# A change to a kernel

A Trainium2 kernel in raw Bass. Each change is traced through the code before it is run; then its result is given, and at the end why.

## The inputs

From the reference program:

~~~python
D_MODEL = 2048
BATCH = 1
SEQ = 512
DEPTH = 2
N_MEM = 256
Q_BLOCK = 128
RMS_EPS = 1e-6
NEG_INF = -1e30
MAX_POS_OFFSET = 1024
S5_WIDTH = 1024
S5_GROUP = 16
S5_GROUPS = S5_WIDTH // S5_GROUP
S5_STATE = 64
S5_DT_MIN = 1e-3
S5_DT_MAX = 1e-1
FOX_HEADS = 8
FOX_HEAD_DIM = 128
FOX_WIDTH = FOX_HEADS * FOX_HEAD_DIM
FOX_FORGET_BIAS = 2.0
MEM_HEADS = 4
MEM_HEAD_DIM = 128
MEM_WIDTH = MEM_HEADS * MEM_HEAD_DIM
MLA_HEADS = 8
MLA_Q_RANK = 512
MLA_KV_RANK = 512
MLA_NOPE = 128
MLA_ROPE = 64
MLA_V = 128
MLA_WIDTH = MLA_HEADS * MLA_V
ROPE_THETA = 10000.0
NSA_HEADS = 8
NSA_KV_GROUPS = 2
NSA_HEAD_DIM = 128
NSA_WIDTH = NSA_HEADS * NSA_HEAD_DIM
NSA_KV = NSA_KV_GROUPS * NSA_HEAD_DIM
NSA_CMP_LEN = 32
NSA_CMP_STRIDE = 16
NSA_CMP_HIDDEN = 256
NSA_SLC_BLOCK = 64
NSA_SLC_TOPK = 16
NSA_WINDOW = 512
FORCE_SCORE = 1e6
T5_BUCKETS = 32
T5_MAX_DIST = 1024
N_EVEN = (DEPTH + 1) // 2
N_ODD = DEPTH // 2
EVEN_IN = sum(EVEN_SPLITS)
ODD_IN = sum(ODD_SPLITS)
~~~

The reference program's inputs, by name, type and shape:

~~~text
x: float32 [1, 512, 2048]
mem: float32 [1, 256, 2048]
positions: int32 [1, 512]
norm_g: float32 [2, 2048]
mem_norm_g: float32 [2048]
final_norm_g: float32 [2048]
t5_table: float32 [32, 8]
w_out: float32 [2, 2560, 2048]
mem_w_kv: float32 [2, 2048, 1024]
even_w_in: float32 [1, 2048, 7176]
s5_lam_re: float32 [1, 64, 64]
s5_lam_im: float32 [1, 64, 64]
s5_log_dt: float32 [1, 64]
s5_b_re: float32 [1, 64, 64, 16]
s5_b_im: float32 [1, 64, 64, 16]
s5_c_re: float32 [1, 64, 16, 64]
s5_c_im: float32 [1, 64, 16, 64]
s5_d: float32 [1, 64, 16]
s5_w_glu: float32 [1, 1024, 1024]
fox_b_f: float32 [1, 8]
odd_w_in: float32 [1, 2048, 6744]
mla_g_cq: float32 [1, 512]
mla_g_ckv: float32 [1, 512]
mla_w_uq: float32 [1, 512, 1536]
mla_w_ukv: float32 [1, 512, 2048]
nsa_cmp_pe: float32 [1, 2, 32, 128]
nsa_cmp_w1: float32 [1, 2, 4096, 256]
nsa_cmp_w2: float32 [1, 2, 256, 128]
~~~

## The kernel

This version passes the check below. Parts that the changes do not touch are left out, as marked.

~~~python
import numpy as np
import math
from contextlib import ExitStack
import concourse.bass as bass
from concourse import mybir
F32 = mybir.dt.float32
F32R = mybir.dt.float32r
I32 = mybir.dt.int32
BF16 = mybir.dt.bfloat16
ACT = mybir.ActivationFunctionType
ALU = mybir.AluOpType
AX = mybir.AxisListType.X
ds = bass.ds
P = 128
D = 2048
T = 512
# ... lines 17 to 20 left out
EVEN_IN = 7176
# ... lines 22 to 24 left out
KM = MIX // P
# ... lines 26 to 28 left out
COLS = 512
def const_inputs():
    half = 32
# ... lines 32 to 38 left out
    first = [float(np.argmax(bucket >= b)) for b in range(1, 32)]
    thr = np.tile(np.array([-1e30] + first, np.float32), 4).reshape(P, 1)
    return {"c_inv": inv.astype(np.float32), "c_sgn": sgn, "c_thr": thr}
def build(nc, a):
    x, mem = a["x"][0], a["mem"][0]
    out = a["out"][0]
    with ExitStack() as ctx:
        def sb(name, shape, dt=F32):
            return ctx.enter_context(nc.sbuf_tensor(name, shape, dt))
        def sem(name):
            return ctx.enter_context(nc.semaphore(name))
        def dram(name, shape, dt=F32):
            return nc.dram_tensor(name, shape, dt, kind="Internal").ap()
        yE = dram("yE", (EVEN_IN, T))
# ... lines 53 to 63 left out
        S = sb("S", [P, 16384])
# ... lines 65 to 69 left out
        PS = ctx.enter_context(nc.psum_tensor("PS", [P, 8, 512], F32))
# ... lines 71 to 74 left out
        banks_free = sem("banks_free")
# ... lines 76 to 111 left out
        OUT0A = job("OUT0A", a["w_out"][0][0:1024, :], 8, 4, mode="T", hi=0, lo=KM)
# ... lines 113 to 121 left out
        def sp_slot(sp, j, c, s, n, q, rounds, early, part0):
# ... lines 123 to 129 left out
            if j is O1 and isinstance(c, int) and c in (5, 6):
                for half in range(2):
                    sp.dma_start(wraw[:, q, :, 256 * half:256 * half + 256],
                                 j["w"][:, 2 * s:2 * s + 2, ds(3648 + 512 * half + 256 * (c - 5), 256)]).then_inc(w_loaded[q], 16)
# ... lines 134 to 184 left out
        def pe_slot(pe, j, c, s, n, q, free, bank=0):
# ... lines 186 to 324 left out
        def dve_var(dve, v):
            t = v["tiles"]
            dve.wait_ge(sq_done, [2, 6, 22, 38][v["k"]])
            if v["k"] >= 2:
                nc.vector.tensor_reduce(small[:, 0:4], sqp[:, :, :], AX, ALU.add).then_inc(sq_sum, 1)
                dve.wait_ge(sq_sum, v["k"] - 1)
            nc.vector.tensor_scalar(small[:, 4:4 + t], small[:, 0:t], 1.0 / D, EPS, ALU.mult, ALU.add).then_inc(rms_step, 1)
        def dve_rms(dve, v):
# ... lines 333 to 341 left out
            nc.vector.tensor_scalar(r1, r1, -0.5, 1.5, ALU.mult, ALU.add).then_inc(rms_step, 1)
# ... lines 343 to 470 left out
        def pool_prep_loads(pool):
            for i, n in enumerate(("s5_lam_re", "s5_lam_im")):
                pool.dma_start(pt[0:32, i, :], a[n][0].rearrange("(j e) p -> j (e p)", e=2)).then_inc(prep_in, 16)
            pool.dma_start(pt[0:32, 2, 0:2], a["s5_log_dt"][0].rearrange("(j e) -> j e", e=2)).then_inc(prep_in, 16)
            for i, n in enumerate(("s5_b_re", "s5_b_im")):
                pool.dma_start(bc[:, i, :, :], a[n][0].rearrange("g p c -> (g p) c").rearrange("(j q) c -> q j c", q=P)).then_inc(prep_in, 16)
            for i, n in enumerate(("s5_c_re", "s5_c_im")):
# ... lines 478 to 480 left out
        def pool_prep(pool):
            k = [0]
            pool.wait_ge(prep_in, 16 * 9)
            def ts(o, i, s1, s2, o1=ALU.mult, o2=ALU.add):
                link(nc.gpsimd.tensor_scalar(o, i, s1, s2, o1, o2))
            def tt(o, i, j_, op=ALU.mult):
                link(nc.gpsimd.tensor_tensor(o, i, j_, op))
# ... lines 488 to 491 left out
            def exp_parts(xx, kk, rr, q, two, twoi, t):
# ... lines 493 to 495 left out
                tt(rr, xx, t, ALU.add)
                ts(t, kk, 2.12194440e-4, None, ALU.mult, ALU.bypass)
                tt(rr, rr, t, ALU.add)
                ts(kk, kk, -127.0, 127.0, ALU.max, ALU.min)
                ts(twoi, kk, 127.0, 8388608.0, ALU.add, ALU.mult)
# ... lines 501 to 509 left out
            tt(t_(5, 2), t_(5, 2), t_(20, 2), ALU.add)
            dt = pt[R, 5, 0:2].unsqueeze(2).broadcast_to([32, 2, 64])
# ... lines 512 to 517 left out
            tt(t_(9), t_(9), t_(6), ALU.add)
            ts(t_(10), t_(9), 1.0, None, ALU.add, ALU.bypass)
            ts(t_(3), t_(8), 1.0 / TWO_PI, MAGIC)
            ts(t_(3), t_(3), MAGIC, None, ALU.subtract, ALU.bypass)
            for cst in (C1, C2, C3):
                ts(t_(6), t_(3), -cst, None, ALU.mult, ALU.bypass)
                tt(t_(8), t_(8), t_(6), ALU.add)
# ... lines 525 to 532 left out
            tt(t_(14), t_(14), t_(6), ALU.add)
# ... lines 534 to 538 left out
            ts(t_(18), t_(17), 1.0, None, ALU.add, ALU.bypass)
            tt(t_(18), t_(18), t_(9))
            tt(t_(18), t_(18), t_(17), ALU.add)
# ... lines 542 to 544 left out
            tt(t_(3), t_(3), t_(4), ALU.add)
# ... lines 546 to 550 left out
            ts(t_(16), t_(18), 1.0, None, ALU.add, ALU.bypass)
# ... lines 552 to 564 left out
        def pe_prep(pe, s):
            if s == 1:
                pe.wait_ge(prep, prep_all_n)
                pe.wait_ge(nt_lo, 2 * KD)
                for i, row in enumerate((10, 11, 12, 13, 21, 2, 16, 15)):
# ... lines 570 to 588 left out
        def pool_cprime(pool):
            pool.wait_ge(prepE, 9)
            pool.wait_ge(nt_pe, 2 * KD)
            f3 = [prm[:, 4 + i, :].unsqueeze(2).broadcast_to([P, 32, 16]) for i in range(2)]
# ... lines 593 to 602 left out
            nc.gpsimd.tensor_tensor(u2, u2, u3, ALU.add).then_inc(cprime, 1)
# ... lines 604 to 607 left out
        def pool_powers(pool):
# ... lines 609 to 612 left out
            pool.dma_start(dD, a["s5_d"][0].rearrange("(a g) c -> a (g c)", a=1).broadcast_to([32, 1024])).then_inc(prep_in, 16)
# ... lines 614 to 616 left out
            def tt(o, i, j_, op=ALU.mult):
                k[0] += 1
                nc.gpsimd.tensor_tensor(o, i, j_, op).then_inc(cprime, 1)
# ... lines 620 to 626 left out
            for n in (1, 2, 4):
                src, dst = slice(8 - n, 8), slice(8 - 2 * n, 8 - n)
                by = [pw[:, i, 8 - n, :].unsqueeze(1).broadcast_to([P, n, 32]) for i in range(2)]
# ... lines 630 to 635 left out
                tt(pw[:, 1, dst, :], pw[:, 1, dst, :], tmp, ALU.add)
# ... lines 637 to 640 left out
            tt(dD, dD, ident[96:128, 112:128].unsqueeze(1).broadcast_to([32, 64, 16]))
# ... lines 642 to 675 left out
        def dve_f(dve, m):
            j4 = slice(4 * m, 4 * m + 4)
            col = lambda k: prm[:, k, j4].unsqueeze(2).broadcast_to([P, 4, 64])
            time = timeS.unsqueeze(1).broadcast_to([P, 4, 64])
# ... lines 680 to 683 left out
            nc.vector.tensor_copy(magB[:, :, :, 1:64], mag8[:, j4].unsqueeze(1).unsqueeze(3).broadcast_to([P, 2, 4, 63])).then_inc(f_step, 1)
# ... lines 685 to 687 left out
            nc.vector.tensor_scalar(fS, fS, MAGIC, None, ALU.add).then_inc(f_step, 1)
# ... lines 689 to 695 left out
            nc.vector.tensor_tensor(fS, fS, gS, ALU.add).then_inc(f_step, 1)
            dve.wait_ge(f_step, n + 8)
            nc.vector.tensor_scalar(fS, fS, -0.4999999, 0.4999999, ALU.max, ALU.min).then_inc(f_step, 1)
        def act_tab(act, m):
# ... lines 700 to 705 left out
            nc.scalar.activation(cosS, cosS, ACT.Sin, scale=-TWO_PI, bias=half_pi).then_inc(tab_ok, 1)
        def dve_product(dve, step, n, out, cr, ci, k0, sign):
            by = [pw[:, i, k0:k0 + 8, 4 * n:4 * n + 4].rearrange("p k j -> p j k").unsqueeze(3).broadcast_to([P, 4, 8, 16]) for i in range(2)]
            tmp = tA.rearrange("p (j s c) -> p j s c", j=4, s=8), tB.rearrange("p (j s c) -> p j s c", j=4, s=8)
            cr, ci = [v.unsqueeze(2).broadcast_to([P, 4, 8, 16]) for v in (cr, ci)]
# ... lines 711 to 715 left out
            nc.vector.tensor_tensor(out[:, 0], out[:, 0], tmp[0], ALU.subtract if sign > 0 else ALU.add).then_inc(step, 1)
            dve.wait_ge(step, 6 * n + 4)
            if sign > 0:
                nc.vector.tensor_tensor(out[:, 1], out[:, 1], tmp[1], ALU.add).then_inc(step, 1)
# ... lines 720 to 733 left out
        def dve_k(dve, m):
# ... lines 735 to 739 left out
            nc.vector.tensor_tensor(KS[96:128, :, :], src[96:128, :, :], dD[:, 8 * m:8 * m + 8, :], ALU.add).then_inc(k_ev, 1)
        def dve_r(dve, m):
# ... lines 742 to 744 left out
            both = lambda v: v.unsqueeze(1).broadcast_to([P, 2, 4, 64])
# ... lines 746 to 752 left out
            nc.vector.tensor_tensor(R2[:, 0], A2[:, 0], B2[:, 1], ALU.add).then_inc(r_step, 1)
            nc.vector.tensor_tensor(R2[:, 1], A2[:, 1], B2[:, 0], ALU.subtract).then_inc(r_step, 1)
            dve.wait_ge(r_step, n + 4)
            nc.vector.tensor_tensor_scan(RS, magS, RS, 0.0, ALU.mult, ALU.add).then_inc(r_step, 1)
# ... lines 757 to 763 left out
            nc.vector.tensor_tensor(stS[:, 1, :, 1:65], A2[:, 1], B2[:, 0], ALU.add).then_inc(r_step, 1)
        def pe_set(pe, m):
# ... lines 766 to 769 left out
            for i in range(2):
                for j_ in range(4):
                    mm = nc.tensor.transpose(PS[:, 4 + i, j_ * P:j_ * P + P], BP[:, i, j_].rearrange("p s c -> p (s c)"), ident[:, :])
# ... lines 773 to 779 left out
        def pe_k(pe, m):
# ... lines 781 to 783 left out
            for j_ in range(4):
                for i in range(2):
                    mm = nc.tensor.matmul(PS[:, 7, 32 * j_:32 * j_ + 32], BP[:, i, j_].rearrange("p s c -> p (s c)"), exc[:, i, j_, :],
# ... lines 787 to 802 left out
        def pe_x(pe, m):
            pe.wait_ge(set_ev, 4 * (m + 1))
            for i in range(2):
                for j_ in range(4):
                    mm = nc.tensor.matmul(PS[:, 4 + i, j_ * P:j_ * P + P], WT[:, i, j_, :], US[:, 2 * j_:2 * j_ + 2, :], start=True, stop=True)
# ... lines 808 to 816 left out
        def pe_y(pe, m, half):
            if half == 0:
# ... lines 819 to 822 left out
            for j_ in (2 * half, 2 * half + 1):
                dst = [PS[0:64, 6 + e, j_ * P:j_ * P + P] for e in range(2)]
                for e in range(2):
                    nc.tensor.matmul(dst[e], US[:, 2 * j_ + e, :], MT[:, 2 * j_ + e, :], start=True, stop=False)
                for i in range(2):
                    for e in range(2):
                        q = slice(e * 64, e * 64 + 64)
                        mm = nc.tensor.matmul(dst[e], stS[q, i, j_, 0:64], WO[q, i, j_].rearrange("p s c -> p (s c)"), start=False, stop=(i == 1))
                        if i == 1 and j_ % 2 == 1:
                            mm.then_inc(y_pe, 1)
        def act_y(act, m, half):
            act.wait_ge(y_pe, 4 * m + 3 + half)
            if m:
                act.wait_ge(yt_pe, m)
            nc.scalar.activation(Yn.rearrange("p t (j e c) -> p j t e c", j=4, e=2)[:, :, :, half, :],
                                 PS[0:64, 6 + half, :].rearrange("p (j t c) -> p j t c", j=4, t=8), ACT.Copy).then_inc(yn_ev, 1)
# ... lines 839 to 890 left out
                if s == 6 and m < 7:
                    dve_bp(dve, m + 1)
            return hook
        zin, gelu_ok, zhi_ok, zlo_ok, zg_ok = sem("zin"), sem("gelu_ok"), sem("zhi_ok"), sem("zlo_ok"), sem("zg_ok")
        sig_ok, mixs = sem("sig_ok"), sem("mixs")
        fin_, fch = sem("f_in"), sem("fch")
# ... lines 897 to 903 stand in the diff
        def act_z(act, s):
            if s in (1, 3):
                k = 4 * (s // 2)
                if s == 1:
                    act.wait_ge(zin, 64)
                nc.scalar.activation(zS[:, k:k + 4, :], zS[:, k:k + 4, :], ACT.Gelu_apprx_tanh).then_inc(gelu_ok, 1)
# ... lines 910 to 933 left out
        def dve_glu(dve, c):
            for f in range(4):
# ... lines 936 to 941 left out
                nc.vector.tensor_tensor(yvS[k % 2], sgS[k % 2], gsS[:, k, :], ALU.mult).then_inc(mixs, 1)
                dve.wait_ge(mixs, 3 * k + 1)
                nc.vector.tensor_copy(A[:, k, :], yvS[k % 2]).then_inc(mixs, 1)
                dve.wait_ge(mixs, 3 * k + 2)
                nc.vector.tensor_tensor(A[:, KM + k, :], yvS[k % 2], A[:, k, :].bitcast(F32), ALU.subtract).then_inc(mixs, 1)
        def act_forget(act):
            act.wait_ge(fin_, 32)
            nc.scalar.activation(lnS, flS, ACT.Abs, bias=fb).then_inc(fch, 1)
# ... lines 950 to 952 left out
            nc.scalar.activation(lnS, lnS, ACT.Ln, bias=one_sb[0:8, 0:1]).then_inc(fch, 1)
        def dve_forget(dve):
            dve.wait_ge(fin_, 32)
            nc.vector.tensor_scalar(mnS, flS, fb, 0.0, ALU.add, ALU.min).then_inc(fch2, 1)
# ... lines 957 to 960 left out
            nc.vector.tensor_tensor_scan(mnS, one_sb[0:8, 0:1].broadcast_to([8, T]), mnS, 0.0, ALU.mult, ALU.add).then_inc(fch2, 1)
# ... lines 962 to 965 left out
        def dve_out(dve, j, c, h0):
            for t in range(4):
# ... lines 968 to 971 left out
                nc.vector.tensor_tensor(dst, PS[:, 4 * (c % 2) + t, :], dst, ALU.add).then_inc(banks_free, 1)
        S5C = 3
        maskneg = sb("maskneg", [P, P])
# ... lines 975 to 979 left out
        HEADS0, UNITS0 = 12, 48
# ... lines 981 to 984 left out
        class Att:
            def __init__(self, name, upp, units, tile0, n_heads, base, n_in, in_off, vt, scale):
                self.name, self.upp, self.units, self.tile0, self.heads = name, upp, units, tile0, n_heads
                self.pairs = n_heads // 2
                self.uph = upp // 2
                self.scale = scale
                self.vt = vt
                self.inp = [[s_tile(in_off + 512 * (n_in * r + i)) for i in range(n_in)] for r in range(2)]
                o = base
                nv = max(1, len(vt))
                self.v = [s_tile(o + 512 * nv * r, nv).rearrange("p (s j d) -> p s j d", s=nv, j=4) for r in range(2)]
                o += 1024 * nv
                self.p = [s_tile(o + 512 * r) for r in range(4)]
                o += 2048
                self.pt = [s_tile(o + 512 * r) for r in range(2)]
                o += 1024
                self.tmp = [s_tile(o + 512 * r) for r in range(2)]
                self.end = o + 1024
                self.b0 = HEADS0 // 2
                self.tile0 -= 2 * self.b0
                self.sc, self.mx, self.ex, self.rc, self.nr, self.tr, self.ev, self.pv = a_sc, a_mx, a_ex, a_rc, a_nr, a_tr, a_ev, a_pv
# ... lines 1006 to 1012 stand in the diff
            return b * k + c
        def known_negative(b, k, c):
            return isinstance(b, int) and b * k + c <= 0
        def wait(eng, s_, b, k, c):
            if not known_negative(b, k, c):
                eng.wait_ge(s_, b * k + c)
        SB = (0, 1, 4, 5)
        TB = (2, 6)
        OB = (3, 7)
        def unit(t, x):
            return t.units[x % t.uph]
        def pe_scores(pe, t, b, x):
            u = unit(t, x)
            r = (x // t.uph) % 2
            bank = PS[:, SB[x % 4], :]
            if x % t.uph == 0:
                pe.wait_ge(t.ld[r], b * t.ld_inc + (t.ld_inc * (1 - t.b0) + t.ld0))
            wait(pe, t.ex, b, t.upp, x - 3)
            u["score"](pe, bank, r, b, x)
        def dve_max(dve, t, b, x):
            u = unit(t, x)
            w, c = u["w"], x % 4
            bank = PS[:, SB[x % 4], 0:w]
            dve.wait_ge(t.sc, num(b, t.upp, x + 1))
# ... lines 1037 to 1043 stand in the diff
        def act_exp(act, t, b, x):
            u = unit(t, x)
            w, c = u["w"], x % 4
            act.wait_ge(t.mx, num(b, t.upp, x + 1))
            wait(act, t.tr, b, t.upp, x - 3)
            wait(act, t.nr, b, t.upp, x - 3)
            nc.scalar.activation(t.p[x % 4][:, 0:w], PS[:, SB[x % 4], 0:w], ACT.Exp, bias=stats[:, 4 + c:5 + c],
                                 scale=-1.0 if u["bias"] else 1.0, accum_out=stats[:, 8 + c:9 + c]).then_inc(t.ex, 1)
# ... lines 1052 to 1056 left out
        def dve_norm_p(dve, t, b, x):
# ... lines 1058 to 1060 left out
            if u["gate"]:
                u["gate"](dve, t, b, x, w, c)
# ... lines 1063 to 1065 left out
        def pe_turn(pe, t, b, x):
# ... lines 1067 to 1069 left out
            for j_ in range(u["nb"]):
                mm = nc.tensor.transpose(PS[:, TB[x % 2], j_ * P:j_ * P + P], t.p[x % 4][:, j_ * P:j_ * P + P], ident[:, :])
            mm.then_inc(t.tr, 1)
        def act_turned(act, t, b, x):
            u = unit(t, x)
            n = u["nb"] * P
# ... lines 1076 to 1078 left out
        def pe_values(pe, t, b, x):
            u = unit(t, x)
            r = (x // t.uph) % 2
            h0 = x // t.uph
            if x % t.uph == 0:
# ... lines 1084 to 1088 left out
            for j_ in range(u["nb"]):
                mm = nc.tensor.matmul(PS[:, OB[r], i * P:i * P + P], u["v"](r, j_), t.pt[x % 2][:, j_ * P:j_ * P + P],
                                      start=(j_ == 0 and u["first"]), stop=(j_ == u["nb"] - 1 and u["last"]))
            mm.then_inc(t.pv, 1)
        def vt_at(t, x):
            steps = {0: (), 1: (2,), 2: (0, 2)}[len(t.vt)]
            return (x // t.uph, steps.index(x % t.uph)) if x % t.uph in steps else None
        def pe_vt(pe, t, b, x):
# ... lines 1097 to 1104 left out
            for j_ in range(4):
                mm = nc.tensor.transpose(PS[:, OB[r], j_ * P:j_ * P + P], t.inp[r][t.vt[k]][:, j_ * P:j_ * P + P], ident[:, :])
# ... lines 1107 to 1114 left out
        def dve_finish(dve, t, b, h):
            r = h % 2
            tile = num(b, 2, t.tile0 + h)
            dve.wait_ge(t.pv, num(b, t.upp, t.uph * (h + 1)))
            wait(dve, t.fin, b, 2, h + 1)
            dve.wait_ge(t.gl[r], b * 16 + (16 + 16 * (h // 2) + t.gl0))
# ... lines 1121 to 1127 left out
        def run_pairs(eng, t, body, unrolled=False):
            body(t.b0, range(0, t.upp))
            if unrolled:
                for b in range(t.b0 + 1, t.b0 + t.pairs):
                    body(b, range(0, t.upp))
            else:
                with eng.Fori(t.b0 + 1, t.b0 + t.pairs) as b:
                    body(b, range(0, t.upp))
            body(t.b0 + t.pairs, range(0, LV + 1), tail=True)
        def pe_att(pe, t):
            def body(b, xs, tail=False):
                first = isinstance(b, int) and b == t.b0
                for x in xs:
# ... lines 1141 to 1143 left out
                    if (x >= LT or not first) and not (tail and x >= LT):
                        pe_turn(pe, t, b, x - LT)
                    if (x >= LV or not first) and not (tail and x >= LV):
                        pe_values(pe, t, b, x - LV)
            run_pairs(pe, t, body)
# ... lines 1149 to 1152 left out
        def dve_att(dve, t):
            def body(b, xs, tail=False):
                first = isinstance(b, int) and b == t.b0
                for x in xs:
                    last = (x >= 1 or not first) and not (tail and x >= 1)
                    if (x - LV) % t.uph == 0 and ((x - LV) // t.uph > 0 or not first):
                        dve_finish(dve, t, b, (x - LV) // t.uph - 1)
                    if not tail:
                        dve_max(dve, t, b, x)
                    if last:
# ... lines 1163 to 1169 stand in the diff
                for x in xs:
                    if not tail:
                        act_vt(act, t, b, x)
                    if (x >= LT or not first) and not (tail and x >= LT):
                        act_turned(act, t, b, x - LT)
                    if not tail:
                        act_exp(act, t, b, x)
            run_pairs(act, t, body)
        def pool_mla(pool, t):
            def gate(r, head, row):
                wait(pool, t.fin0, *head)
                pool.dma_start(t.inp[r][-1], yO[ds(num(*row) * P + 4096, P), :]).then_inc(t.gl[r], 16)
            gate(0, (t.b0, 2, -1), (t.b0, 2, -2 * t.b0))
            pool_sum(pool, qrS, 1)
            with pool.Fori(t.b0 + 1, t.b0 + t.pairs) as b:
                h = num(b, 2, -2 * t.b0)
                pool_rotary_load(pool, h)
                gate(1, (b, 2, -2), (b, 2, -1 - 2 * t.b0))
                wait(pool, t.sc, b, t.upp, -t.uph)
                wait(pool, t.vtp, b, 2, t.v0 - 1)
                mla_qkv(pool, h, 0, t.ld[0])
                pool_rotary_turn(pool, h)
                pool_sum(pool, qrS, 0)
                wait(pool, t.sc, b, t.upp, 0)
                wait(pool, t.vtp, b, 2, t.v0)
                mla_qkv(pool, num(b, 2, 1 - 2 * t.b0), 1, t.ld[1])
                pool_sum(pool, qrS, 1)
                gate(0, (b, 2, -1), (b, 2, -2 * t.b0))
            gate(1, (t.b0 + t.pairs, 2, -2), (t.b0 + t.pairs, 2, -1 - 2 * t.b0))
        def causal_mask(bank, w):
            return nc.tensor.matmul(bank[:, w - P:w], identR[:, :], masknegR[:, :], start=False, stop=True)
        ORDER = (3, 0, 2, 1)
        def blocks(score, v, bias=None, gate=None, full=None):
            return [dict(i=i, w=full or (i + 1) * P, nb=(full or (i + 1) * P) // P, score=score(i), v=v, bias=bias, gate=gate,
                         first=True, last=True) for i in ORDER]
# ... lines 1205 to 1218 stand in the diff
                self.end = self.start[1:] + [len(units)]
                self.steps = len(units) + LV
                span = self.steps / 4
                self.cut, self.pe_end, self.chunk_end = [], {}, []
                done = 0
                for x in range(self.steps):
                    c, at = min(int(x / span), 3), x - int(x / span) * span
                    last = math.ceil((c + 1) * span) - 1 - gap
                    a0 = math.ceil(c * span)
                    want = 96 * c + (96 if x >= last else 96 * (x - a0 + 1) // (last - a0 + 1))
                    if c == 0:
                        want = max(want, 48)
                    mid = done + (want - done + 1) // 2
                    self.cut.append((done, mid, want))
                    for n in range(done // 24, want // 24):
                        self.pe_end[n] = x
                    if want == 96 * (c + 1) and len(self.chunk_end) == c:
                        self.chunk_end.append(x)
                    done = want
                assert done == 384
                self.first_splits = {1: () if l else (2, 3), 2: tuple(n for n in range(4, N_FILL + 4) if self.pe_end[n - 4] < 2)}
                self.splits = {x: tuple(n for n in range(4, N_FILL + 4) if self.pe_end[n - 4] + 1 == x) for x in range(3, self.steps + 1)}
                assert sum(map(len, self.splits.values())) + len(self.first_splits[2]) == N_FILL
        def seq_fill(pe, t, m0, m1):
            j = t.fill
            while m0 < m1:
# ... lines 1245 to 1250 left out
                if c == 0 and t.l == 1 and m0 % 24 == 0:
                    pe.wait_ge(MLA.fin, MLA.done - 6 + 2 * s)
# ... lines 1253 to 1273 left out
        def seq_scores(pe, t, x):
            u, U = t.units[x], t.u0 + x
            if u["k"] == 0:
                pe.wait_ge(a_ld[u["r"]], t.ld0[0] + u["ld"])
# ... lines 1278 to 1281 left out
            u["score"](pe, PS[:, 4 + x % 2, :]).then_inc(a_sc, 1)
        def seq_turn(pe, t, x):
# ... lines 1284 to 1286 left out
            for j_ in range(u["nb"]):
                mm = nc.tensor.transpose(PS[:, 6, j_ * P:j_ * P + P], seqP[x % 4][:, j_ * P:j_ * P + P], ident[:, :])
            mm.then_inc(a_tr, 1)
        def seq_values(pe, t, x):
            u, U = t.units[x], t.u0 + x
            if u["k"] == 0:
                pe.wait_ge(a_vld[u["r"]], t.vld0 + u["vld"])
# ... lines 1294 to 1296 left out
            for j_ in range(u["nb"]):
                mm = nc.tensor.matmul(PS[:, 7, i * P:i * P + P], u["v"](j_), seqT[x % 2][:, j_ * P:j_ * P + P],
                                      start=(j_ == 0 and u["first"]), stop=(j_ == u["nb"] - 1 and u["last"]))
# ... lines 1300 to 1312 left out
        def seq_resid(act, t, x):
            j = t.fill
            for c, e in enumerate(t.chunk_end):
# ... lines 1316 to 1322 left out
        def seq_turned(act, t, x):
            u, U = t.units[x], t.u0 + x
            n = u["nb"] * P
# ... lines 1326 to 1329 left out
        def seq_exp(act, t, x):
# ... lines 1331 to 1335 left out
            nc.scalar.activation(seqP[c][:, 0:w], PS[:, 4 + x % 2, 0:w], ACT.Exp, bias=stats[:, 4 + c:5 + c],
                                 scale=-1.0 if u["bias"] is not None else 1.0, accum_out=stats[:, 8 + c:9 + c]).then_inc(a_ex, 1)
        def dve_seq(dve, t):
            j = t.fill
            for x in range(t.steps + 3):
                if x - LV in t.end:
                    seq_finish(dve, t, t.end.index(x - LV))
                for c, e in enumerate(t.chunk_end):
# ... lines 1344 to 1352 left out
        def seq_add(dve, t, c, f):
# ... lines 1354 to 1360 left out
            nc.vector.tensor_tensor(stage[:, f, :], PS[:, f, :], stage[:, f, :], ALU.add).then_inc(banks_free, 1)
        def seq_max(dve, t, x):
            u, U = t.units[x], t.u0 + x
            w, c = u["w"], x % 4
            bank, top = PS[:, 4 + x % 2, 0:w], stats[:, 4 + c:5 + c]
            dve.wait_ge(a_sc, U + 1)
# ... lines 1367 to 1372 stand in the diff
        def seq_norm(dve, t, x):
            u, U = t.units[x], t.u0 + x
            w, c = u["w"], x % 4
            dve.wait_ge(a_ex, U + 1)
            if x >= 4:
                dve.wait_ge(a_nr, U - 3)
# ... lines 1379 to 1381 left out
            if u["gate"] is not None:
                nc.vector.tensor_scalar(p, p, stats[:, 12 + c:13 + c], u["gate"], ALU.mult, ALU.mult).then_inc(a_nr, 1)
            else:
                nc.vector.tensor_scalar(p, p, stats[:, 12 + c:13 + c], None, ALU.mult).then_inc(a_nr, 1)
        def seq_finish(dve, t, H):
            G, r = t.h0 + H, H % 2
            gate = t.units[t.start[H]]["out_gate"]
            dve.wait_ge(a_pv, t.u0 + t.end[H])
            dve.wait_ge(a_fin, G + 1)
            dve.wait_ge(a_gl[r], t.gl0 + 16 * (H // 2 + 1))
            nc.vector.tensor_tensor(seqO[r], PS[:, 7, :], gate, ALU.mult).then_inc(a_fin0, 1)
# ... lines 1393 to 1396 left out
        def pool_seq(pool, t, early=0):
            def qk(H):
                if H >= 2:
                    pool.wait_ge(a_sc, t.u0 + t.end[H - 2])
                    if t.units[t.start[H - 2]]["bias"] is not None:
# ... lines 1402 to 1407 left out
            def gate(H):
# ... lines 1409 to 1415 left out
            for H in range(n):
                if H == 0 and early == 0:
                    qk(0)
                if H == 0 and n > 1:
                    v(0)
                    qk(1)
                    gate(0)
# ... lines 1423 to 1426 left out
                gate(H)
        resid_in = sem("resid_in")
        seqV = [s_tile(1024 * r, 2).rearrange("p (s j d) -> p s j d", s=2, j=4) for r in range(2)]
# ... lines 1430 to 1432 left out
        def head_units(H, units, **head):
            ld, vld = head.pop("ld"), head.pop("vld")
            out_ = []
            for k, u in enumerate(units):
                out_.append(dict(u, H=H, r=H % 2, k=k, ld=ld, vld=vld, vn=head["vn"], **{n: head[n] for n in ("out_gate", "gate_rows", "load_qk", "load_v")}))
            return out_
        def fox_head(h):
            r = h % 2
            q, k, g = [S[:, 8192 + 1536 * r + 512 * i:8704 + 1536 * r + 512 * i] for i in range(3)]
# ... lines 1442 to 1458 stand in the diff
            q, k, v = [S[:, o:o + n] for o, n in (((6144, 512), (6656, 256), (6912, 256)), ((7168, 512), (11264, 256), (11520, 256)))[r]]
            v = v.rearrange("p (j d) -> p j d", j=2)
            g = S[:, 12288 + 512 * r:12800 + 512 * r]
            def score(i):
                def run(pe, bank):
                    return nc.tensor.matmul(bank[:, 0:NMEM], q[:, i * P:i * P + P], k, start=True, stop=True)
                return run
            def load_qk(pool, s_):
                pool.dma_start(q, y[q_row + h * P:q_row + h * P + P, :]).then_inc(s_, 16)
                pool.dma_start(k, kmD[l][h * P:(h + 1) * P, :]).then_inc(s_, 16)
            def load_v(pool, s_):
                pool.dma_start(v, vmD[l][:, h * P:(h + 1) * P].rearrange("(j p) d -> p j d", p=P)).then_inc(s_, 16)
# ... lines 1471 to 1477 stand in the diff
        kvD = dram("kvD", (2048, T))
        cmpD = dram("cmpD", (2, P, NPAD + P))
        h1_out = sem("h1_out")
        thr = sb("thr", [P, 1])
        pec = sb("pec", [P, 2, 32])
# ... lines 1483 to 1510 left out
        def pool_t5_loads(pool):
# ... lines 1512 to 1514 left out
            pool.dma_start(poskI, a["positions"].broadcast_to([P, T])).then_inc(t5_in, 16)
# ... lines 1516 to 1549 left out
        def dve_t5_ind(dve, n):
# ... lines 1551 to 1555 left out
            for j_ in range(4):
                nc.vector.tensor_scalar(indS[n % 4][j_][:, 0:w], poskS[:, 0:w], atS[:, 4 * n + j_:4 * n + j_ + 1], None,
                                        ALU.is_le).then_inc(t5_ind, 1)
        def pe_t5(pe, n):
            w, g = (n // 8 + 1) * P, n % 8
            bank = PS[:, 4 + n % 4, :]
# ... lines 1562 to 1564 left out
            for i in range(3):
                for j_ in range(4):
                    nc.tensor.matmul(bank[32 * j_:32 * j_ + 32, 0:w], dB[i], indS[n % 4][j_][:, 0:w], start=(i == 0), stop=False)
            nc.tensor.matmul(bank[:, w - P:w], identB, mixB[:, 112 - 16 * g:240 - 16 * g], start=False, stop=True).then_inc(t5_pe, 1)
        def act_t5_row(act, n):
            w = (n // 8 + 1) * P
            bank = PS[:, 4 + n % 4, :]
# ... lines 1572 to 1574 left out
            nc.scalar.activation(rowS[n % 2][:, 0:w], bank[:, 0:w], ACT.Copy).then_inc(t5_row, 1)
            nc.scalar.activation(rowS[n % 2][:, w:w + w // 16 - 1], bank[:, 31:w:16], ACT.Copy).then_inc(t5_row, 1)
# ... lines 1577 to 1591 left out
        c_in, cmp_in, w1_in, w1_used, x_ok = sem("c_in"), sem("cmp_in"), [sem(f"w1_in{r}") for r in range(2)], sem("w1_used"), sem("x_ok")
# ... lines 1593 to 1609 left out
        def pool_w2(pool):
            pool.wait_ge(x_ok, 4)
# ... lines 1612 to 1618 left out
        def dve_x(dve):
            dve.wait_ge(cmp_in, 32)
            for k in range(2):
# ... lines 1622 to 1624 left out
                nc.vector.tensor_tensor(XS[k][:, :, 0:31, :], rv, pv, ALU.add).then_inc(x_ok, 1)
                nc.vector.memset(XS[k][:, :, 31, :], 0.0).then_inc(x_ok, 1)
        def dve_c(dve, k):
# ... lines 1628 to 1630 left out
            nc.vector.tensor_scalar(var, var, 1.0 / 512, EPS, ALU.mult, ALU.add).then_inc(rr_step, 1)
# ... lines 1632 to 1638 left out
            nc.vector.tensor_scalar(var, var, -0.5, 1.5, ALU.mult, ALU.add).then_inc(rr_step, 1)
            dve.wait_ge(rr_step, n0 + 5)
            nc.vector.tensor_tensor(r, r, var, ALU.mult).then_inc(rr_step, 1)
        def dve_cn(dve, half):
            dve.wait_ge(rr_step, 6 * half + 6)
            for k in range(4 * half, 4 * half + 4):
# ... lines 1645 to 1670 left out
        def act_c2(act, k):
            act.wait_ge(w1_used, 4 * k + 4)
            if k == 0:
                act.wait_ge(x_ok, 4)
# ... lines 1675 to 1704 left out
        def pe_w1(pe, at):
            for n, g in enumerate(W1_AT):
                if g != at:
                    continue
                if n == 0:
                    pe.wait_ge(x_ok, 4)
# ... lines 1711 to 1730 left out
        def mla_score(i):
            def score(pe, bank, r, b, x):
                w = (i + 1) * P
                q, k = MLA.inp[r][0], MLA.inp[r][1]
                nc.tensor.matmul(bank[:, 0:w], q[:, i * P:i * P + P], k[:, 0:w], start=True, stop=False)
# ... lines 1736 to 1745 stand in the diff
        qa, qb = s_tile(11776), s_tile(12800)
        angS, turnS = s_tile(13824), s_tile(14336)
        posrS, posrI = s_tile(14848), s_tile(15360).bitcast(I32)
        sinR, cosR = turnS, posrS
        rope_ok, rope_in, rope_t, rope_tab, kr_in = sem("rope_ok"), sem("rope_in"), sem("rope_t"), sem("rope_tab"), sem("kr_in")
        rope_ld, rope_c = sem("rope_ld"), sem("rope_c")
        def pool_rotary(pool, src, s_):
            for e in range(2):
                pool.dma_start(qa[64 * e:64 * e + 64, :], src(e, 0, 64)).then_inc(s_, 16)
                pool.dma_start(qb[64 * e:64 * e + 32, :], src(e, 32, 32)).then_inc(s_, 16)
                pool.dma_start(qb[64 * e + 32:64 * e + 64, :], src(e, 0, 32)).then_inc(s_, 16)
        def pool_rope_start(pool):
            pool.wait_ge(cn_ok, 8)
            pool.dma_start(posrI, a["positions"].broadcast_to([P, T])).then_inc(rope_in, 16)
            pool_rotary(pool, lambda e, o, n: yO[6656 + o:6656 + o + n, :], kr_in)
        def dve_rope(dve):
# ... lines 1762 to 1769 left out
            step(nc.vector.tensor_scalar(turnS, angS, 1.0 / TWO_PI, MAGIC, ALU.mult, ALU.add))
            step(nc.vector.tensor_scalar(turnS, turnS, MAGIC, None, ALU.subtract))
            for cst in (C1, C2, C3):
                step(nc.vector.scalar_tensor_tensor(angS, turnS, -cst, angS, ALU.mult, ALU.add))
# ... lines 1774 to 1777 left out
        def act_rope(act):
# ... lines 1779 to 1782 left out
            nc.scalar.activation(cosR, cosR, ACT.Sin, scale=-1.0, bias=half_pi).then_inc(rope_tab, 1)
# ... lines 1784 to 1787 left out
        def pool_sum(pool, dst, e):
            half = slice(64 * e, 64 * e + 64)
            nc.gpsimd.tensor_tensor(dst[half, :], qa[half, :], qb[half, :], ALU.add).then_inc(rope_ok, 1)
# ... lines 1791 to 1797 left out
        def mla_qkv(pool, h, r, s_):
# ... lines 1799 to 1802 left out
            pool.dma_start(MLA.inp[r][0], quD[ds(h * 192, P), :]).then_inc(s_, 16)
            pool.dma_start(kv, kvD[ds(h * 256, 2 * P), :].rearrange("(s p) t -> p s t", s=2)).then_inc(s_, 16)
# ... lines 1805 to 1813 left out
        def nsa_head(h):
            r, grp = h % 2, h // 4
            keys = (nsaKs[r], nsaKw[r], nsaKc[r])
            def score(i, which, w):
                def run(pe, bank):
                    return nc.tensor.matmul(bank[:, 0:w], nsaQ[r][:, i * P:i * P + P], keys[which][:, 0:w], start=True, stop=True)
                return run
            def load_qk(pool, s_):
                pool.dma_start(nsaQ[r], yO[1024 + h * P:1152 + h * P, :]).then_inc(s_, 16)
                for k in range(2):
                    pool.dma_start((nsaKs, nsaKw)[k][r], yO[2560 + 256 * k + grp * P:2688 + 256 * k + grp * P, :]).then_inc(s_, 16)
                pool.dma_start(nsaB[r], biasD[:, h, :]).then_inc(s_, 16)
                if h == 0:
                    pool.wait_ge(cmp_out, 32)
                pool.dma_start(nsaKc[r], cmpD[grp, :, 0:NPAD]).then_inc(s_, 16)
            def load_v(pool, s_):
                pool.dma_start(nsaVc[r], cmpD[grp, :, NPAD:]).then_inc(s_, 16)
                for k in range(2):
                    pool.dma_start(seqV[r][:, k, :, :], vO[:, 256 * k + grp * P:256 * k + grp * P + P].rearrange("(j p) d -> p j d", p=P)).then_inc(s_, 16)
            units = []
            for i in ORDER:
                w = (i + 1) * P
                for which in (0, 1, 2):
# ... lines 1837 to 1839 left out
                    units.append(dict(i=i, w=n, nb=1 if which == 2 else i + 1, score=score(i, which, n),
                                      v=(lambda j_, k=which: seqV[r][:, k, j_, :] if k < 2 else nsaVc[r]), bias=nsaB[r][:, o:o + n],
                                      gate=gtmS[:, i, col:col + 1], first=which == 0, last=which == 2))
            return head_units(h, units, ld=80 * (h // 2 + 1), vld=48 * (h // 2 + 1), vn=3, out_gate=nsaG[r],
                              gate_rows=yO[5120 + h * P:5248 + h * P, :], load_qk=load_qk, load_v=load_v)
        SEQ1 = Seq(1, [u for h in range(8) for u in nsa_head(h)] + [u for h in range(4) for u in mem_head(1, h, yO, 3584, 6144, 320, 192)], OUT1A, h1D, 3)
# ... lines 1846 to 1863 left out
        def dve_final(dve):
# ... lines 1865 to 1868 left out
            last = slice(3 * COLS, 4 * COLS)
            for t in range(4):
                if t < 2:
                    nc.vector.tensor_scalar(hrows[:, t, 0:3 * COLS], hrows[:, t, 0:3 * COLS], r[:, t:t + 1], None, ALU.mult).then_inc(fin_ok, 1)
                nc.vector.scalar_tensor_tensor(hrows[:, t, last], hrows[:, t, last], r[:, t:t + 1], gfS[:, last], ALU.mult, ALU.mult).then_inc(fin_ok, 1)
# ... lines 1874 to 1880 left out
        block = ctx.enter_context(nc.Block())
        @block.sync
# ... lines 1883 to 1895 left out
        @block.gpsimd
        def _(pool):
            for i, g in enumerate((a["norm_g"][0], a["norm_g"][1], a["mem_norm_g"])):
# ... lines 1899 to 1901 left out
            nc.gpsimd.memset(maskneg[:, :], 0.0).then_inc(ident_ok, 1)
            nc.gpsimd.memset(ident[:, :], 0.0).then_inc(ident_ok, 1)
            pool.wait_ge(ident_ok, 4)
            nc.gpsimd.affine_select(out=maskneg[:, :], in_=maskneg[:, :], compare_op=ALU.is_ge, fill=NEG, base=0,
# ... lines 1906 to 1928 left out
            for k in range(2):
                pool.dma_start(zS[:, 4 * k:4 * k + 4, :], yS[512 * k:512 * k + 512, :].rearrange("(f p) t -> p f t", p=P)).then_inc(zin, 16)
                pool.dma_start(gsS[:, 4 * k:4 * k + 4, :], yE[1024 + 512 * k:1536 + 512 * k, :].rearrange("(f p) t -> p f t", p=P)).then_inc(zin, 16)
# ... lines 1932 to 1934 left out
            pool.dma_start(flS, yE[7168:7176, :]).then_inc(fin_, 16)
            pool.wait_ge(cum_ok, 1)
            pool.dma_start(cumD, cumS).then_inc(cum_out, 16)
# ... lines 1938 to 1940 left out
            pool_seq(pool, SEQ0)
            pool.wait_ge(a_fin, 2 + HEADS0)
            pool.wait_ge(stored, 16 * (OUT0A["stored0"] + 4))
# ... lines 1944 to 1964 left out
            pool_sum(pool, krS, 0)
            pool_sum(pool, krS, 1)
# ... lines 1967 to 1969 left out
            pool_sum(pool, qrS, 0)
            mla_qkv(pool, 0, 0, MLA.ld[0])
            pool.wait_ge(w1_used, 8)
            mla_qkv(pool, 1, 1, MLA.ld[1])
            pool.wait_ge(stored, 16 * OUT1A["stored0"])
            pool_mla(pool, MLA)
            pool.wait_ge(slot_used, OUT1A["slot0"])
            pool_seq(pool, SEQ1, 1)
            pool.wait_ge(MLA.fin, MLA.done)
            pool_seq(pool, SEQ1, 2)
            pool.wait_ge(a_fin, MLA.done + HEADS0)
# ... lines 1981 to 1983 left out
            pool.dma_start(gfS, a["final_norm_g"].rearrange("(a d) -> a d", a=1).broadcast_to([P, D])).then_inc(gf_in, 16)
        @block.scalar
        def _(act):
# ... lines 1987 to 2001 left out
            for n_, j in list(enumerate(plan[:4]))[1:]:
# ... lines 2003 to 2017 left out
            seq_split(act, lambda e, n, q, r: act_slot(e, OUT0A, n, q, r, False), SEQ0, range(2))
            act_glu(act, 1)
            act_seq(act, SEQ0)
# ... lines 2021 to 2042 left out
            for c in range(1, 3):
                act_chunk(act, UQ, c, lambda: act_evac(act, UQ, c - 1, ACT.Copy, MLA.scale))
            act_chunk(act, UKV, 0, lambda: act_evac(act, UQ, 2, ACT.Copy, MLA.scale))
# ... lines 2046 to 2052 left out
            act_att(act, MLA)
# ... lines 2054 to 2063 left out
        @block.tensor
        def _(pe):
# ... lines 2066 to 2083 left out
            pe_seq(pe, SEQ0)
# ... lines 2085 to 2103 left out
            pe_att(pe, MLA)
            pe.wait_ge(MLA.fin0, 2 * MLA.b0 + 8)
            pe_seq(pe, SEQ1)
            pe_chunk_of_heads(pe, OUT1B, MLA.done)
            for c in range(1, 4):
                pe_chunk(pe, OUT1B, c)
        @block.vector
        def _(dve):
            dve.wait_ge(ident_ok, 6)
            nc.vector.tensor_copy(identR[:, :], ident[:, :]).then_inc(mask_ok, 1)
            nc.vector.tensor_copy(masknegR[:, :], maskneg[:, :]).then_inc(mask_ok, 1)
# ... lines 2115 to 2126 left out
            for n_, j in list(enumerate(plan[:4]))[1:]:
# ... lines 2128 to 2142 left out
            split0 = lambda e, n, q, r: dve_slot(e, OUT0A, n, q)
            dve_glu(dve, 0)
            seq_split(dve, split0, SEQ0, (0, 1))
            dve_glu(dve, 1)
            dve_att_start(dve)
            dve_seq(dve, SEQ0)
# ... lines 2149 to 2172 left out
            dve_chunk(dve, UQ, 0, lambda s: dve_cn_low(dve, 1 + s))
            dve_chunk(dve, UQ, 1, lambda s: dve_cn_low(dve, 3) if s == 0 else None)
            dve_chunk(dve, UQ, 2)
            dve_rope(dve)
            for c in range(4):
                dve_chunk(dve, UKV, c)
# ... lines 2179 to 2184 stand in the diff
            dve.wait_ge(glog_ok, 1)
            nc.vector.tensor_tensor(gtmS[:, 0, 0:24:3], gtmS[:, 0, 0:24:3], cm01[:, 0:1].broadcast_to([P, 8]), ALU.mult).then_inc(p_zero, 1)
            dve.wait_ge(p_zero, 5)
            dve_seq(dve, SEQ1)
            for c in range(4):
                dve_chunk(dve, OUT1B, c, lambda s: dve_out(dve, OUT1B, c - 1, 32) if c and s == 2 else dve_gain(dve, c - 1) if c and s == 5 else None, 0 if c else 4)
# ... lines 2191 to 2195 left out
def kernel(**inputs):
# ... lines 2197 to 2204 left out
    aps["out"] = nc.dram_tensor("out_0_dram", (1, T, D), F32, kind="ExternalOutput").ap()
# ... lines 2206 to 2208 left out
~~~

## The check

Each version is built for the chip and then run in the instruction-level simulator with its race detector on. The run must end, and the outputs must be finite and agree with the reference within bounds. A version can fail by a data race, a semaphore race, a deadlock, NaN or inf, wrong values, a read of memory that it has not written, or a refusal by the build. The simulator fills memory that was never written with NaN and refuses most reads of bytes that still belong to an earlier tile.

## Change 1, to the kernel above

~~~diff
--- before.py
+++ after.py
@@ -897,7 +897,7 @@
         zS = S[:, 0:4096].rearrange("p (k t) -> p k t", k=8)
         gsS = S[:, 4096:8192].rearrange("p (k t) -> p k t", k=8)
         sgS = [S[:, 12288 + 512 * r:12800 + 512 * r] for r in range(2)]
-        yvS = [S[:, 13312 + 512 * r:13824 + 512 * r] for r in range(2)]
+        yvS = [S[:, 11264 + 512 * r:11776 + 512 * r] for r in range(2)]
         flS, lnS = S[0:8, 14336:14848], S[0:8, 14848:15360]
         mnS = S[0:8, 15360:15872]
         fb = small[0:8, 24:25]
@@ -1006,7 +1006,7 @@
                 self.fin0, self.fin1, self.fin = a_fin0, a_fin1, a_fin
                 self.vtp, self.vte = sem("v_turned"), sem("v_out")
                 self.ld, self.gl = a_ld, a_gl
-                self.ld0, self.gl0 = 16 * HEADS0, 0
+                self.ld0, self.gl0 = 16 * HEADS0 - 64, 0
                 self.v0 = -2 * self.b0
                 self.done = 2 * self.b0 + n_heads + 2
         def num(b, k, c):
@@ -1037,7 +1037,7 @@
             wait(dve, t.ex, b, t.upp, x - 3)
             top = stats[:, 4 + c:5 + c]
             if u["bias"]:
-                nc.vector.tensor_tensor_reduce(bank, bank, u["bias"]((x // t.uph) % 2)[:, 0:w], -1.0, 3e38, ALU.add, ALU.min,
+                nc.vector.tensor_tensor_reduce(bank, bank, u["bias"]((x // t.uph) % 2)[:, 512 - w:512], -1.0, 3e38, ALU.add, ALU.min,
                                                accum_out=top).then_inc(t.mx, 1)
             else:
                 nc.vector.tensor_reduce(top, bank, AX, ALU.max, negate=True).then_inc(t.mx, 1)
@@ -1163,7 +1163,7 @@
                         dve_recip(dve, t, b, x - 1)
                     if last:
                         dve_norm_p(dve, t, b, x - 1)
-            run_pairs(dve, t, body)
+            run_pairs(dve, t, body, unrolled=True)
         def act_att(act, t):
             def body(b, xs, tail=False):
                 first = isinstance(b, int) and b == t.b0
@@ -1205,14 +1205,16 @@
         INV_SQ = 128.0 ** -0.5
         cumS = S[0:8, 15872:16384]
         cumD = dram("cumD", (8, T))
-        cumB = [S[:, 14336 + 512 * r:14848 + 512 * r] for r in range(2)]
+        FOX_OFF = [0, 128, 384, 768]
+        foxB = [S[:, 13312 + 1280 * r:14592 + 1280 * r] for r in range(2)]
+        fox_in, fox_mask = [sem(f"fox_in{r}") for r in range(2)], sem("fox_mask")
         cum_ok, cum_out = sem("cum_ok"), sem("cum_out")
         N_FILL = 16
         class Seq:
             def __init__(self, l, units, fill, resid, gap):
                 self.l, self.units, self.fill, self.resid = l, units, fill, resid
                 self.u0, self.h0 = ((0, 0), (UNITS0 + 32, HEADS0 + 8))[l]
-                self.ld0 = [(0, 16 * HEADS0 + 128)[l]] * 2
+                self.ld0 = [(0, 16 * HEADS0 + 64)[l]] * 2
                 self.gl0 = (0, 8 * HEADS0 + 64)[l]
                 self.vld0 = (0, 8 * HEADS0)[l]
                 self.start = [x for x, u in enumerate(units) if u["k"] == 0]
@@ -1367,6 +1369,8 @@
             if x >= 4:
                 dve.wait_ge(a_ex, U - 3)
             if u["bias"] is not None:
+                if t.l == 0:
+                    dve.wait_ge(fox_mask, u["masked"])
                 nc.vector.tensor_tensor_reduce(bank, bank, u["bias"], -1.0, 3e38, ALU.add, ALU.min, accum_out=top).then_inc(a_mx, 1)
             else:
                 nc.vector.tensor_reduce(top, bank, AX, ALU.max, negate=True).then_inc(a_mx, 1)
@@ -1442,17 +1446,22 @@
             def score(i):
                 def run(pe, bank):
                     w = (i + 1) * P
-                    nc.tensor.matmul(bank[:, 0:w], q[:, i * P:i * P + P], k[:, 0:w], start=True, stop=False)
-                    return causal_mask(bank, w)
+                    return nc.tensor.matmul(bank[:, 0:w], q[:, i * P:i * P + P], k[:, 0:w], start=True, stop=True)
                 return run
             def load_qk(pool, s_):
                 qk = S[:, 8192 + 1536 * r:9216 + 1536 * r].rearrange("p (s t) -> p s t", s=2)
+                for i in ORDER:
+                    w, o = (i + 1) * P, FOX_OFF[i]
+                    pool.dma_start(foxB[r][:, o:o + w], cumD[h:h + 1, 0:w].broadcast_to([P, w])).then_inc(fox_in[r], 16)
                 pool.dma_start(qk, yE[2048:4096, :].rearrange("(s r) t -> r s t", s=2)[h * P:(h + 1) * P, :, :]).then_inc(s_, 16)
-                pool.dma_start(cumB[r], cumD[h:h + 1, :].broadcast_to([P, T])).then_inc(s_, 16)
+                pool.wait_ge(fox_in[r], 64 * (h // 2 + 1))
+                for i in ORDER:
+                    block = foxB[r][:, FOX_OFF[i] + i * P:FOX_OFF[i] + i * P + P]
+                    nc.gpsimd.tensor_tensor(block, block, maskneg[:, :], ALU.add).then_inc(fox_mask, 1)
             def load_v(pool, s_):
                 pool.dma_start(seqV[r][:, 0, :, :], vE[:, h * P:(h + 1) * P].rearrange("(j p) d -> p j d", p=P)).then_inc(s_, 16)
-            return head_units(h, [dict(i=i, w=(i + 1) * P, nb=i + 1, score=score(i), v=lambda j_: seqV[r][:, 0, j_, :], bias=cumB[r][:, 0:(i + 1) * P],
-                                       gate=None, first=True, last=True) for i in ORDER], ld=32 * (h // 2 + 1), vld=16 * (h // 2 + 1), vn=1,
+            return head_units(h, [dict(i=i, w=(i + 1) * P, nb=i + 1, score=score(i), v=lambda j_: seqV[r][:, 0, j_, :], bias=foxB[r][:, FOX_OFF[i]:FOX_OFF[i] + (i + 1) * P],
+                                       masked=4 * h + n + 1, gate=None, first=True, last=True) for n, i in enumerate(ORDER)], ld=16 * (h // 2 + 1), vld=16 * (h // 2 + 1), vn=1,
                               out_gate=g, gate_rows=yE[5120 + h * P:5248 + h * P, :], load_qk=load_qk, load_v=load_v)
         def mem_head(l, h, y, q_row, g_row, ld0, vld0):
             H, r = 8 + h, h % 2
@@ -1471,7 +1480,7 @@
             return head_units(H, [dict(i=i, w=NMEM, nb=2, score=score(i), v=lambda j_: v[:, j_, :], bias=None, gate=None, first=True, last=True)
                                   for i in ORDER], ld=ld0 + 32 * (h // 2 + 1), vld=vld0 + 16 * (h // 2 + 1), vn=1,
                               out_gate=g, gate_rows=y[g_row + h * P:g_row + h * P + P, :], load_qk=load_qk, load_v=load_v)
-        SEQ0 = Seq(0, [u for h in range(8) for u in fox_head(h)] + [u for h in range(4) for u in mem_head(0, h, yE, 6144, 6656, 128, 64)], OUT0A, x, 1)
+        SEQ0 = Seq(0, [u for h in range(8) for u in fox_head(h)] + [u for h in range(4) for u in mem_head(0, h, yE, 6144, 6656, 64, 64)], OUT0A, x, 1)
         h1D = dram("h1D", (T, D))
         biasD = dram("biasD", (P, 8, LB))
         quD = dram("quD", (1536, T))
@@ -1736,10 +1745,16 @@
                 if x % 4 == 0:
                     pe.wait_ge(rope_ok, num(b, 2, x // 4 + 3 - 2 * MLA.b0))
                 half = slice(64 * r, 64 * r + 64)
-                nc.tensor.matmul(bank[:, 0:w], qrS[half, i * P:i * P + P], krS[half, 0:w], start=False, stop=False)
-                causal_mask(bank, w).then_inc(MLA.sc, 1)
+                nc.tensor.matmul(bank[:, 0:w], qrS[half, i * P:i * P + P], krS[half, 0:w], start=False, stop=True).then_inc(MLA.sc, 1)
             return score
-        MLA = Att("mla", 8, blocks(mla_score, lambda r, j_: MLA.v[r][:, 0, j_, :]), 0, 8, 0, 4, 5120, (2,), 192.0 ** -0.5)
+        maskS = S[:, 5120:5632]
+        mask_row = sem("mask_row")
+        def dve_mla_mask(dve):
+            dve.wait_ge(x_ok, 4)
+            nc.vector.memset(maskS[:, 0:384], 0.0).then_inc(mask_row, 1)
+            nc.vector.tensor_copy(maskS[:, 384:512], maskneg[:, :]).then_inc(mask_row, 1)
+            dve.wait_ge(mask_row, 2)
+        MLA = Att("mla", 8, blocks(mla_score, lambda r, j_: MLA.v[r][:, 0, j_, :], lambda r: maskS), 0, 8, 0, 4, 5120, (2,), 192.0 ** -0.5)
         MLA.ld_inc = 32
         qrS, krS = s_tile(10240), s_tile(11264)
         MLA.inp[0] = [s_tile(10752), s_tile(12288), s_tile(13312), s_tile(9216)]
@@ -2179,6 +2194,7 @@
                 if c == 1:
                     dve_rope_sign(dve)
             seq_split(dve, lambda e, n, q, r: dve_slot(e, OUT1A, n, q), SEQ1, range(4))
+            dve_mla_mask(dve)
             dve_att(dve, MLA)
             for r in range(4):
                 nc.vector.memset(seqP[r], 0.0).then_inc(p_zero, 1)
~~~

### Trace

1. The hunks in order.
- `yvS` moves from S columns 13312..14336 to 11264..12288.
- MLA `ld0` falls by 64 on `a_ld`.
- `dve_max` slices its bias `512 - w:512`.
- `dve_att` unrolls its pairs in Python.
- `cumB` becomes `foxB` (2 x 1280 columns from 13312), with `fox_in[r]` and `fox_mask` new. SEQ1 `ld0` falls by 64.
- `seq_max` waits on `fox_mask` when `t.l == 0`.
- Fox scores drop the mask matmul. `load_qk` makes four broadcasts and four GpSimd adds, and `ld` becomes 16 per head.
- SEQ0's memory heads take `ld0` 64.
- MLA scores drop the mask matmul and get the bias `maskS`, S 5120..5632, filled by `dve_mla_mask` before `dve_att`.

2. `a_ld` counts. Fox puts one increment of 16 per head on the `s_` of its parity: 4 heads give 64. A memory head gives 32, so 2 heads add 64 and SEQ0 ends at 128 per parity. MLA starts at `16 * 12 - 64 = 128`. `MLA.ld_inc = 32`, b0 = 6: at b=6 the wait is 6*32 + 32*(-5) + 128 = 160, at b=9 it is 256. SEQ1 `ld0` is 192 + 64 = 256, and its first head waits 256 + 80. The first SEQ0 memory head waits 64 + 32 = 96, the last 128. All match.

3. Fox layout. Widths 128, 256, 384, 512 at offsets 0, 128, 384, 768 end at 1280. `foxB[0]` is 13312..14592 and `foxB[1]` is 14592..15872; `cumS` begins at 15872. Fox q, k, g fill 8192..11264. The diagonal block of i=3 is 768 + 384 .. 768 + 512, the last 128 columns of its slice; i=0 is 0..128. `maskneg` is query by key, as the identity matmul used it, so the placement is right.

4. Is every byte of `foxB` complete when DVE reads it? Each head issues four DMAs of 16 on `fox_in[r]`. Head 0 waits 64, head 2 waits 128, head 6 waits 256. Each is the full total of its parity, so no partial increments can satisfy it. Pool then adds on four disjoint blocks, each raising `fox_mask`. Head 0 unit 0 waits 1, head 3 unit 2 waits 15, head 7 unit 3 waits 32. Both the adds and the units follow `ORDER`. The Trainium skill makes a Pool instruction's completion join all eight cores, so waiting on that count covers the block. The other columns landed before Pool passed `fox_in`.

5. Does the reload of `foxB[r]` overtake readers? `qk(H)` for H >= 2 waits `a_sc` to `end[H - 2]`, and under `bias is not None` goes on to a left-out wait, whose condition covers the same bias readers as before. A DVE read also implies the Pool add before it through `fox_mask`. The printed guard still applies, since the new bias is not None. The wait in `load_qk` depends only on DMAs already issued, so Pool cannot be part of a cycle there.

6. `foxB` also covers `mnS` (15360..15872), which `cumB` did not. Pool executes `pool.wait_ge(cum_ok, 1)` and stores `cumS` before `pool_seq`. The cumulative sum is made from `mnS` before `cum_ok`; the last lines of `dve_forget` are left out, but nothing printed reads `mnS` later. `flS` and `lnS` were already reused by `cumB`.

7. `yvS` at 11264..12288. `foxB[0]` may load while `dve_glu(1)` runs, so the old place would have collided; the new one does not meet `sgS` (12288..13312), `gsS`, or fox's 8192..11264. The odd memory heads put k and v at 11264..11776. The first, H=9, loads after the scores of H=7, which need `a_ex`, hence `a_mx` from DVE work issued after `dve_glu(1)`. PE also needs A made from those values. The S5 tenants of 11264 are left out.

8. Arithmetic of the bias path. `tensor_tensor_reduce(bank, bank, bias, -1.0, 3e38, ALU.add, ALU.min)` leaves the negated sum in the bank and the negated maximum in `top`; `act_exp` uses `scale=-1.0 if u["bias"]`, giving exp(s - max). The lambda is truthy, and called with r it returns `maskS`. Masked entries hold 1e30 and exp gives 0. One PSUM input and one SBUF input, fp32 output: legal on VectorE.

9. Slices for MLA: w=128 reads 384..512, the triangle; w=384 reads 128..512, 256 zeros then the triangle; w=512 reads all. The memset covers 0..384 and the copy 384..512, and `dve.wait_ge(mask_row, 2)` precedes every read. `maskneg` was complete at `ident_ok` 6.

10. Bank handling. ACT waits `t.mx`, which now follows the rewrite; PE reuses the bank after `t.ex`. The last score matmul carries `stop=True` and the `MLA.sc` increment. The stats slot is guarded by the existing `t.ex` wait. Unrolled b = 7, 8, 9 produces the same `wait_ge` values; the tail at b=10 is unchanged.

11. Who else owns 5120..5632 during MLA? Att puts v at 0..1024, p to 3072, pt to 4096, tmp to 5120. `inp[1]` is 7168..9216, and `inp[0]` is overridden to 10752, 12288, 13312, 9216. `qrS`, `krS` and `qa`, `qb` are above 10240. So MLA itself leaves the range alone.

12. Before MLA, the compression code may own it. `dve_x` raises `x_ok`, and the new function waits 4. Pool and ACT also start work behind `x_ok` 4, in addresses left out. DVE reaches this point after all UKV chunks and the OUT1A splits. Afterwards, `pool_seq(pool, SEQ1, 1)` loads the first NSA head before `MLA.fin` is complete. The NSA addresses are left out, so whether they include 5120..5632 cannot be read. The memory heads of the same stage begin at 6144. No printed line makes an overlap.

13. Forecast: the counts, slices, signs and bias guards close. The riskiest new access is `maskS` at 5120..5632, between the compression buffers and the early SEQ1 load; `dve.wait_ge(x_ok, 4)` and the relocated `MLA.inp[0]` are the lines that support it. A data race there is the remaining possibility; a pass is expected.

Verdict before the run: it passes the check (chance of passing: 75 in 100).

### Result

The version passed the check. It also gave the right result on a Trainium2 chip.

## Why change 1 passed

A near version failed with a data race:

~~~text
RaceCondition: Single-core race (core 0)
WRITE(S) without proper synchronization with prior op WRITE(S) which is DVE instruction #487, but this WRITE is only synchronized with DVE instructions through #483. The current op is SDMA packets on SWDGE queue 0 (qPoolDynamic) engines 0,1,2,3,4,5,6,7,8,9,10,11,12,13,14,15 (#175 on engine 0).
Prior Instruction I-18279 : DVE TensorTensor wait:S[banks_free]>=71 out=[dt.float32@S_set+13824:[[16384, 128], [1, 512]]] in=[dt.float32@S_set+12800:[[16384, 128], [1, 512]], dt.float32@S_set+4608:[[16384, 128], [1, 512]]] op=AluOpType.mult  update:S[mixs]++1
[cut]
~~~

From that version to this one:

~~~diff
--- before.py
+++ after.py
@@ -898,5 +898,5 @@
         gsS = S[:, 4096:8192].rearrange("p (k t) -> p k t", k=8)
         sgS = [S[:, 12288 + 512 * r:12800 + 512 * r] for r in range(2)]
-        yvS = [S[:, 13312 + 512 * r:13824 + 512 * r] for r in range(2)]
+        yvS = [S[:, 11264 + 512 * r:11776 + 512 * r] for r in range(2)]
         flS, lnS = S[0:8, 14336:14848], S[0:8, 14848:15360]
         mnS = S[0:8, 15360:15872]
~~~

The easiest place to break is the glu staging `yvS` beside the enlarged fox buffers. `foxB[0]` is S columns 13312..14592. `pool_seq` loads it for head 0 with four DMAs, and no printed wait orders those after `dve_glu`: the `a_sc` wait in `qk` applies only for `H >= 2`.

In the near version `yvS` was 13312..14336. The message names DVE I-18279, a multiply writing `S_set+13824`, which is `yvS[1]`. It reads 12800 (`sgS[1]`) and 4608 (`gsS` at k=1). The other side is a Pool-queue DMA write synchronized with DVE only through #483, while the multiply is #487. The message does not print the DMA's columns. Likely it is a head 0 broadcast: the i=3 piece, 14080..14592, and the i=2 piece, 13696..14080, both cross `yvS[1]`.

The line `yvS = [S[:, 11264 + 512 * r:11776 + 512 * r] for r in range(2)]` moves the staging to 11264..12288, between fox q/k/g, which end at 11264, and `sgS`, which starts at 12288. The original kernel was safe because `cumB[0]` began at 14336, exactly where the old `yvS` ended.

The deciding rule is the message's: two writes to the same bytes need an ordering. Here the placement in the code removes the overlap. The simulator and the chip both passed.

The trace in hindsight. The forecast was right. Step 7 decided it: `foxB[0]` may load during the glu work, "so the old place would have collided; the new one does not meet" `sgS`, `gsS` or the fox tiles. The near run confirms the collision, and its DVE operand at 4608 shows it already with k=1. Step 7 left the earlier tenants of 11264 open, step 5 rested on a left-out wait, step 6 on the hidden end of `dve_forget`, and step 12 on left-out addresses; the result settles these for this build. Step 13 named a different access as the riskiest, although the yvS move was the one a near run showed to be necessary.

To carry over. When a buffer loaded early by DMA grows, add up its new column range and compare it with every scratch tile that another engine may still be writing, including tiles that formerly ended exactly where the buffer began.
